# A change to a kernel

A Trainium2 kernel in raw Bass. Each change is traced through the code before it is run; then its result is given, and at the end why.

## The inputs

From the reference program:

~~~python
D_MODEL = 2048
BATCH = 1
SEQ = 512
DEPTH = 2
GRID_W = 64
CTX_LEN = 256
HEAD_DIM = 128
HALF_DIM = HEAD_DIM // 2
AXIS_FREQS = HEAD_DIM // 4
ROPE_THETA = 10000.0
N_HEADS_A = 8
N_KV_A = 2
N_HEADS_B = 8
N_KV_B = 2
G_A = N_HEADS_A // N_KV_A
G_B = N_HEADS_B // N_KV_B
Q_BLOCK = 128
WINDOW = 128
BAND = Q_BLOCK + 2 * WINDOW
ATTN_SCALE = HEAD_DIM ** -0.5
NEG_INF = -1e30
Q_W = (N_HEADS_A + N_HEADS_B) * HEAD_DIM
KV_A_W = N_KV_A * HEAD_DIM
KV_B_W = N_KV_B * HEAD_DIM
KV_W = 2 * KV_A_W + 2 * KV_B_W
ATTN_WIDTH = Q_W
EVEN_IN = Q_W + KV_W + ATTN_WIDTH
POOL_WIDTH = D_MODEL
POOL_SIZES = (2, 4, 8, 16)
N_POOL_GROUPS = len(POOL_SIZES)
POOL_GROUP = POOL_WIDTH // N_POOL_GROUPS
ODD_IN = 2 * POOL_WIDTH
EPS = 1e-6
N_EVEN = (DEPTH + 1) // 2
N_ODD = DEPTH // 2
DEPTH_2 = 1
SB_HEADS = D_MODEL // (2 * HEAD_DIM)
RET_HEADS = D_MODEL // (2 * HEAD_DIM)
SB_WIDTH = SB_HEADS * HEAD_DIM
RET_WIDTH = RET_HEADS * HEAD_DIM
MIX_WIDTH = SB_WIDTH + RET_WIDTH
RET_CHUNK = 128
def setup_inputs(seed=0):
    out = dict(first_inputs(seed))
    for name, value in second_inputs(seed + 1).items():
        if name != "x":
            out[name + "_2"] = value
    return out
def setup_inputs(seed=0):
    import zlib
    import numpy as np
    out = dict(_drawn_inputs(seed))
    spreads = {}
    factors = {'ev_pre_g': 2.772,
     'ev_post_g': 3.002,
     'ev_q_norm': 8.0,
     'ev_k_norm': 8.0,
     'ev_sink': 8.0,
     'od_post_g': 3.659,
     'norm_gain_2': 4.48,
     'sb_q_gain_2': 8.0,
     'sb_k_gain_2': 8.0,
     'ret_norm_gain_2': 8.0}
    for name, (base, spread) in spreads.items():
        noise = np.random.default_rng([zlib.crc32(name.encode()), seed]).standard_normal(out[name].shape)
        drawn = base * np.exp(spread * noise) if base else spread * noise
        out[name] = __import__('jax').numpy.asarray(drawn.astype(out[name].dtype))
    for name, factor in factors.items():
        out[name] = (out[name] * factor).astype(out[name].dtype)
    return out
~~~

## The kernel

This version passes the check below. Parts that the changes do not touch are left out, as marked.

~~~python
from contextlib import ExitStack
import concourse.bass as bass
from concourse import mybir
F32 = mybir.dt.float32
F32R = mybir.dt.float32r
ALU = mybir.AluOpType
ACT = mybir.ActivationFunctionType
AX_X = mybir.AxisListType.X
P = 128
D = 2048
KT = 16
SEQ = 512
CTX = 256
EPS = 1e-6
# ... lines 15 to 31 left out
    def up(self, *keys, by=1):
        self.n += by
        for k in keys:
            self.value[k] = self.n
        return self.sem, by
class Count:
    def then_inc(self, sem, by):
        return self
# ... lines 40 to 46 left out
    def wait_ge(self, sig, key):
        if self.real:
            v = sig.value[key]
            if v > self.past.get(sig.sem.name, 0):
                self.o.wait_ge(sig.sem, v)
                self.past[sig.sem.name] = v
# ... lines 53 to 55 left out
def build(nc, ctx, T, out):
# ... lines 57 to 61 left out
    def place(name, shape, dt, at=None):
# ... lines 63 to 71 left out
    HLO, _ = place("HLO", [P, KT, SEQ], F32R)
    Y, y0 = place("Y", [P, KT, SEQ], F32)
    CT, _ = place("CT", [P, KT, CTX], F32, y0)
    CLO, _ = place("CLO", [P, KT, CTX], F32R, y0)
    CHI, _ = place("CHI", [P, KT, CTX], F32R, y0 + 4 * KT * CTX)
    XN = [place(f"XN{i}", [P, D], F32, h0 + 4 * i * D)[0] for i in range(6)]
    LATE = [place(f"LATE{i}", [P, 4, 256], F32, h0 + 4 * SEQ * (KT + 8 + 2 * i))[0] for i in range(4)]
    NR, NS = 3, 3
# ... lines 80 to 85 left out
    SQ2 = [place(f"SQ{i}", [P, SEQ], F32)[0] for i in range(2)]
    TM, _ = place("TM", [P, SEQ], F32)
    TY, _ = place("TY", [P, SEQ], F32)
    TT_, _ = place("TT", [P, SEQ], F32)
    DUMP, _ = place("DUMP", [P, D], F32, d0)
    RB, _ = place("RB", [P, 6, P], F32, d0 - 2048)
    IDN, _ = place("IDN", [P, P], F32)
    ONE, _ = place("ONE", [P, P], F32)
    CS, _ = place("CS", [P, SEQ], F32)
    SN, _ = place("SN", [P, SEQ], F32)
    MK, _ = place("MK", [P, 3, P], F32)
    COL, _ = place("COL", [P, 304], F32)
    MOD, _ = place("MOD", [P, 3, 48], F32)
    MODX, _ = place("MODX", [P, 32], F32)
    SC, _ = place("SC", [P, 48], F32)
    SM, _ = place("SM", [P, 64], F32)
    s0 = top[0]
    room = end - 32 - s0
    def scratch(name, shape, dt, off):
        size = 4
        for s in shape[1:]:
            size *= s
        assert off + size <= room, (name, off, size, room)
        return place(name, shape, dt, s0 + off)[0]
    K1 = 1024
# ... lines 111 to 114 left out
    PT = scratch("PT", [P, 6, SEQ], F32, 30 * K1)
    QR = scratch("QR", [P, 2, SEQ], F32, 42 * K1)
    MORE = [scratch(f"MORE{i}", [P, 4, 256], F32, 32 * K1 + i * 4 * K1) for i in range(2)]
# ... lines 118 to 124 stand in the diff
    PLO = scratch("PLO", [P, 4, SEQ], F32R, 26112 + 8192)
    RC = scratch("RC", [P, SEQ], F32, 26112 + 16384)
    Q2 = [scratch(f"Q2{i}", [P, 2, SEQ], F32, i * 4 * K1) for i in range(2)]
# ... lines 128 to 134 left out
    WB = [scratch(f"WB{i}", [P, SEQ], F32, 38 * K1 + i * 2 * K1) for i in range(2)]
    TA = [scratch(f"TA{i}", [P, SEQ], F32, 42 * K1 + i * 2 * K1) for i in range(2)]
    TRIR = scratch("TRIR", [P, P], F32R, 46 * K1)
# ... lines 138 to 143 stand in the diff
    G = [[bank("G0"), bank("G1")], [bank("G2"), bank("G3")]]
    S = bank("S", 1024)
    TB = bank("TB")
    OB = bank("OB")
# ... lines 148 to 151 left out
    par, sel, cst, rope, tri, spill, rcd, dkd = map(sig, ("par", "sel", "cst", "rope", "tri", "spill", "rc", "dk"))
    xnd = [sig(f"xn{i}") for i in range(6)]
    back = [sig(f"back{i}") for i in range(4)]
    outd = [sig(f"out{i}") for i in range(4)]
    sigs = raw + mraw + [par, sel, cst, rope, tri, spill, rcd, dkd] + xnd + back + outd
    def on_chip(*names):
        made = [sig(n) for n in names]
        sigs.extend(made)
        return made
    p_col, p_xt, p_stat, p_row, p_cols, p_gemm, p_red, p_score, p_turn, p_pv = on_chip(
        "p_col", "p_xt", "p_stat", "p_row", "p_cols", "p_gemm", "p_red", "p_score", "p_turn", "p_pv")
    p_z, p_cum, p_sv, p_out = on_chip("p_z", "p_cum", "p_sv", "p_out")
    a_intro, a_whi, a_xt, a_sq, a_rs, a_row, a_h, a_ev, a_exp, a_turn, a_silu, a_sqy = on_chip(
        "a_intro", "a_whi", "a_xt", "a_sq", "a_rs", "a_row", "a_h", "a_ev", "a_exp", "a_turn", "a_silu", "a_sqy")
    a_ph, a_st, a_out, a_sum = on_chip("a_ph", "a_st", "a_out", "a_sum")
# ... lines 167 to 174 stand in the diff
    def f(t):
        return t.bitcast(F32)
    def weight(w, n0, nk=KT, k0=0):
        return [w[(k0 + c) * P:(k0 + c + 4) * P, n0:n0 + 256].rearrange("(t p) n -> p t n", p=P)
                for c in range(0, nk, 4)]
    def out_units(w):
        a, b = weight(w, 0), weight(w, 256)
        return [a[:3] + b[:3] + a[3:] + b[3:]] + [weight(w, 256 * i) for i in range(2, 8)]
# ... lines 183 to 202 stand in the diff
    chunks = [c for u in units for c in u]
    first_chunk = [0]
    for u in units:
# ... lines 206 to 217 left out
    mod_jobs = ([("ev", T["ev_mod_w"][0], nb, 0, 0, 160) for nb in range(16, 24)]
                + [("od", T["od_mod_w"][0], nb, 1, 0, 208) for nb in range(24)]
# ... lines 220 to 226 stand in the diff
        return h >= 8
    def kv_of(h):
        return h // 4 if h < 8 else 2 + (h - 8) // 4
    def score_jobs(h, qt):
# ... lines 231 to 234 left out
        lo = 512 - n * P
# ... lines 236 to 238 left out
    def make_plan():
        todo = []
        background = []
        gates = [[], []]
        at = {"load": 0, "split": 0, "use": 0, "unit": 0, "pair": 0}
# ... lines 244 to 246 left out
        def put(*stage):
            todo.append(stage)
# ... lines 249 to 252 left out
        def split_next():
            put("split", at["split"])
            at["split"] += 1
            load_next()
        def step(gens):
            for g in list(gens):
                if next(g, False) is False and g in background:
                    background.remove(g)
        def finish(g):
            if g in background:
                for _ in g:
                    pass
                background.remove(g)
# ... lines 266 to 272 stand in the diff
            at["pair"] += n // 8 + 1
            for c in range(n):
                i = at["use"]
                at["use"] += 1
                while at["split"] <= i:
                    split_next()
# ... lines 279 to 287 stand in the diff
                for nt in range(2):
# ... lines 289 to 295 stand in the diff
            def work(u, i, c, last):
                uu, k0 = TWO[c]
                pair = (first + uu) % 2
                if c == 3:
                    gated(pair)
                if c == 6:
# ... lines 302 to 308 stand in the diff
            def work(u, i, c, last):
                for t in range(tiles):
# ... lines 311 to 339 left out
        mods = mod_stream()
# ... lines 341 to 406 left out
        for nt in range(2):
# ... lines 408 to 410 left out
        task = chain([norm_rope(("k", 0), True), norm_rope(("kc", 0), True),
                      norm_rope(("k", 1), True), norm_rope(("kc", 1), True)])
        background.append(task)
        u, pair = gemm("hc", 1)
        finish(task)
        for nt in range(2):
            put("k_copy", 1, nt, pair, u)
        task = chain([norm_rope(("k", 2), False), norm_rope(("k", 3), False)])
        background.append(task)
        pair = at["pair"] % 2
# ... lines 421 to 472 left out
        task = None
        for p in range(8):
# ... lines 475 to 481 left out
            task = pair_task(p)
            background.append(task)
        h_unit = u
        def project_out(layer, h_unit):
# ... lines 486 to 492 left out
            for k in range(12):
                put("y_split", layer, k, h_unit)
            u, first = gemm_two(layer, tail)
# ... lines 496 to 524 stand in the diff
                yield
        need_mods(7)
# ... lines 527 to 533 stand in the diff
            yield
            yield
# ... lines 536 to 547 left out
        def pool_product(g):
            mix_last[g] = at["unit"] + 1
            for uu in range(2):
                u, pair = gemm("p", g)
                for nt in range(2):
                    gated(0)
                    gated(1)
# ... lines 555 to 567 stand in the diff
            for uu in range(2):
                u, pair = gemm("h", 2)
                silu(2, 4 * g + 2 * uu, pair, u)
        h_unit = u
        finish(task)
        pool_product(3)
        need_mods(8 + 23)
# ... lines 575 to 581 stand in the diff
            while events:
                for stage in events.pop(t, []):
# ... lines 584 to 612 left out
        def ret_task(n):
# ... lines 614 to 632 left out
                events.setdefault(t + 15, []).append(("rt_norm", h))
            for _ in timed(events):
# ... lines 635 to 644 stand in the diff
            for i in range(2):
                put("v3_copy", n, i, pair, u)
            if task is not None:
                finish(task)
            task = sb_task(n) if n < 4 else ret_task(n)
# ... lines 650 to 652 left out
        h_unit = u
        need_mods(8 + 24 + 23)
        project_out(3, h_unit)
        for _ in write_out(3):
# ... lines 657 to 661 left out
        what, n = key
# ... lines 663 to 679 left out
    def operand(kind, layer, k):
        if kind == "p":
            return PHI[:, k, :], PLO[:, k, :], (v_pool, (layer, "lo", 3))
        if kind == "y":
            return HHI[:, k, :], HLO[:, k, :], (v_ysp, (layer, k))
        return HHI[:, k, :], HLO[:, k, :], ((v_h, ("x", k)) if layer == 1 else (v_tile, (layer, k)))
# ... lines 686 to 688 left out
        lo, hi, cur, sh = 1, 544, 1, 1
        for _ in range(level):
# ... lines 691 to 721 left out
    def pool_program(e):
        def add(o, a, b):
            return e.o.tensor_tensor(o, a, b, ADD)
        def scratch_free(layer):
            if layer == 1:
                e.wait_ge(p_pv, 15)
            elif layer == 2:
                e.wait_ge(p_gemm, ("mix", 3))
                e.wait_ge(v_pool, (3, "lo", 3))
            else:
                e.wait_ge(p_sv, (15, "end"))
                e.wait_ge(v_gate, (3, 15))
# ... lines 734 to 737 left out
        for stage, *a in plan:
            if stage == "x_spill":
                q, i = a
                e.wait_ge(p_row, i)
                if q == 0:
                    e.wait_ge(a_xt, (5, 3))
                    e.wait_ge(v_xt, (5, 2))
                e.o.dma_start(XS.ap()[:, 4 * q:4 * q + 4, :], XR[:, 4 * q:4 * q + 4, :]).then_inc(
                    *spill.up((1, q), *([1] if q == 3 else []), by=16))
            elif stage == "x_back":
                layer, q = a
                scratch_free(layer)
# ... lines 750 to 765 stand in the diff
                    e.wait_ge(v_ux, (layer, k, 1))
# ... lines 767 to 786 stand in the diff
            elif stage == "pool_level":
                g, level = a
                cur, nxt, lo, hi, sh = level_of(g, level)
                if level:
                    e.wait_ge(g_pool, (g, level - 1))
                else:
                    e.wait_ge(v_pool, (g, "pairs"))
# ... lines 794 to 822 left out
    def act_program(e):
        sq = [None, None]
        chain = None
        ls = [None, None]
        cum = None
        def af(o, i, fn, bias=0.0, scale=1.0):
            return e.o.activation(o, i, fn, bias=bias, scale=scale)
        def cp(o, i, scale=1.0):
            return e.o.activation(o, i, ACT.Copy, scale=scale)
        def rstd(key, stat, n, bank, count):
            e.wait_ge(p_stat, stat)
            e.wait_ge(v_intro, "eps")
            if chain:
                e.wait_ge(*chain)
            af(TY[:, 0:n], bank, ACT.Ln, SM[:, 50:51], 1.0 / count).then_inc(*a_rs.up((key, 1)))
            e.wait_ge(a_rs, (key, 1))
            af(TY[:, 0:n], TY[:, 0:n], ACT.Exp, 0.0, -0.5).then_inc(*a_rs.up((key, 2)))
# ... lines 840 to 852 left out
        for stage, *a in plan:
# ... lines 854 to 975 left out
            elif stage == "silu_b":
                layer, k, pair, nt, u = a
                e.wait_ge(v_silu, (layer, k, "log"))
                af(SQ2[0][:, :], SQ2[0][:, :], ACT.Exp).then_inc(*a_silu.up((layer, k, 4)))
            elif stage == "y_split":
                layer, k, hu = a
                e.wait_ge(v_gate, (layer, k))
                e.wait_ge(p_gemm, (hu, 1))
                cp(HHI[:, k, :], Y[:, k, :]).then_inc(*a_h.up(("y", layer, k)))
            elif stage == "o_copy":
# ... lines 986 to 1018 stand in the diff
                    e.wait_ge(v_tile, (layer, k, "scaled"))
                    e.wait_ge(p_gemm, (hu, 1))
# ... lines 1021 to 1030 stand in the diff
                cp(UP[0][:, j, 16:528], G[pair][nt][:, :]).then_inc(*a_ev.up(("u", g, j)))
            elif stage == "pool_split":
                g, j = a
                e.wait_ge(v_pool, (g, "mean"))
                if g:
                    e.wait_ge(p_gemm, ("mix", g - 1))
                cp(PHI[:, j, :], UP[pooled_in(g)][:, j, 16:528]).then_inc(*a_ph.up((g, j)))
            elif stage == "tables3":
                e.wait_ge(tri, "sb")
                cp(TRIR[:, :], MK[:, 0, :]).then_inc(*a_intro.up("tri"))
# ... lines 1041 to 1048 stand in the diff
                    *a_ev.up((what + "3", 2 * n + nt)))
            elif stage == "v3_copy":
                n, i, pair, u = a
                e.wait_ge(p_gemm, (u, 1))
                if n >= 2:
                    e.wait_ge(p_sv, (2 * n - 3, "end"))
                cp(V2[n % 2][:, 2 * i:2 * i + 2, :], G[pair][i][:, :].rearrange("p (t n) -> p t n", t=2)).then_inc(
                    *a_ev.up(("v3", n, i)))
            elif stage == "turn3":
                (what, h), half = a
                chain = v_nr, ((what + "3", h), "end" if half else "cross")
# ... lines 1060 to 1112 left out
    def dve_program(e):
        sq = [None, None]
        turned = None
        def tt(o, a, b, op):
            return e.o.tensor_tensor(o, a, b, op)
        def ts(o, a, s1, s2, op0, op1=None):
            return e.o.tensor_scalar(o, a, s1, s2, op0, op1) if op1 else e.o.tensor_scalar(o, a, s1, None, op0)
        def stt(o, a, s, b, op0, op1):
            return e.o.scalar_tensor_tensor(out=o, in0=a, scalar=s, in1=b, op0=op0, op1=op1)
        def rstd(key, n, bank, count):
            t, y = TT_[:, 0:n], TY[:, 0:n]
            e.wait_ge(a_rs, (key, 1))
            ts(TM[:, 0:n], bank, 1.0 / count, EPS, MUL, ADD).then_inc(*v_rs.up((key, 1)))
            e.wait_ge(a_rs, (key, 2))
            tt(t, y, y, MUL).then_inc(*v_rs.up((key, 2)))
            e.wait_ge(v_rs, (key, 2))
            stt(t, t, -0.5, TM[:, 0:n], MUL, MUL).then_inc(*v_rs.up((key, 3)))
            e.wait_ge(v_rs, (key, 3))
            stt(y, t, 1.5, y, ADD, MUL).then_inc(*v_rs.up((key, 4)))
# ... lines 1132 to 1145 left out
        for stage, *a in plan:
# ... lines 1147 to 1154 left out
            elif stage == "x_rstd":
                m, y, t, r = RS[:, 12:18], RS[:, 6:12], RS[:, 18:24], RS[:, 24:30]
                e.wait_ge(a_sum, 5)
                ts(m, RS[:, 0:6], 1.0 / D, EPS, MUL, ADD).then_inc(*v_rs.up(("in", 1)))
                e.wait_ge(a_rs, ("in", 2))
                tt(t, y, y, MUL).then_inc(*v_rs.up(("in", 2)))
                e.wait_ge(v_rs, ("in", 2))
                stt(t, t, -0.5, m, MUL, MUL).then_inc(*v_rs.up(("in", 3)))
# ... lines 1163 to 1168 stand in the diff
                e.wait_ge(p_xt, "cast")
                e.o.tensor_copy(TY[:, :], TB[:, :]).then_inc(*v_xt.up("cast"))
            elif stage == "row_cols":
# ... lines 1172 to 1335 left out
            elif stage == "y_split":
                layer, k, hu = a
                e.wait_ge(a_h, ("y", layer, k))
                tt(HLO[:, k, :], Y[:, k, :], f(HHI[:, k, :]), SUB).then_inc(*v_ysp.up((layer, k)))
            elif stage == "o_copy":
                layer, k, pair, nt, u, done = a
                if layer == 3:
                    e.wait_ge(p_gemm, done)
                    e.wait_ge(v_mod, 55)
                    e.wait_ge(v_ysp, (3, 15))
# ... lines 1346 to 1384 stand in the diff
                    e.wait_ge(a_h, ("t", layer, j))
                    stt(HLO[:, j, :], SQ2[j % 2][:, :], MOD[:, layer - 1, j:j + 1], f(HHI[:, j, :]), ADD,
                        SUB).then_inc(*v_tile.up((layer, j)))
                    sq[j % 2] = v_tile, (layer, j)
            elif stage == "pool_first":
                g, = a
                e.wait_ge(a_ev, ("u", g, 3))
# ... lines 1392 to 1499 left out
            elif stage == "x_out":
                q, i = a
                if i % 2:
# ... lines 1503 to 1507 left out
                    e.o.tensor_copy(XO[i][:, :], OB[:, :]).then_inc(*v_out.up((q, i)))
    def pe_program(e):
        tb, ob = (v_intro, "sink"), None
        gf = [[None, None], [None, None]]
        sf = [None, None]
        def mm(o, l, r, start, stop):
# ... lines 1514 to 1519 stand in the diff
            return mm(o, wl, hi, False, stop)
        e.wait_ge(cst, "cst")
# ... lines 1522 to 1526 left out
        for stage, *a in plan:
# ... lines 1528 to 1604 left out
            elif stage == "mm":
# ... lines 1606 to 1609 left out
                for j in (2 * jj, 2 * jj + 1):
# ... lines 1611 to 1616 left out
                    if kind == "hc":
                        e.wait_ge(v_h, ("c", k))
                        if k == 0 and nt == 0:
                            e.wait_ge(*ob)
                        t = split_mm(OB[:, nt * CTX:(nt + 1) * CTX], wh[:, j, cols], wl[:, j, cols], CHI[:, k, :],
                                     CLO[:, k, :], k == 0 and nt == 0, last and j == 3)
                    if j == 3 and (nt or last):
                        named = ([i] if nt else []) + ([(u, nt)] if last else [])
                        if kind == "p" and nt and u == mix_last[layer]:
# ... lines 1626 to 1638 stand in the diff
                    t = split_mm(G[pair][nt][:, :], wh[:, j, cols], wl[:, j, cols], hi, lo, k == 0, k == 15)
                    if k == 15 or nt and j == 3:
                        t.then_inc(*p_gemm.up(*([i] if nt and j == 3 else []),
                                              *([(u, "two", uu, nt)] if k == 15 else [])))
            elif stage == "mt":
# ... lines 1644 to 1648 left out
                for j in range(4):
                    k = 4 * c + j
                    if t_ < 4:
                        cols = slice(t_ * P, t_ * P + P)
                        hi, lo = HHI[:, k, cols], HLO[:, k, cols]
                        ready, key = operand("h", layer, k)[2]
                    else:
                        cols = slice((t_ - 4) * P, (t_ - 4) * P + P)
                        hi, lo = CHI[:, k, cols], CLO[:, k, cols]
# ... lines 1658 to 1710 left out
            elif stage == "turn":
# ... lines 1712 to 1719 left out
                if part:
                    ob = a_turn, (h, qt, part)
                else:
                    tb = a_turn, (h, qt, part)
# ... lines 1724 to 1733 left out
            elif stage == "gate":
                ob = v_gate, (1, a[0])
            elif stage == "silu_b":
                layer, k, pair, nt, u = a
                gf[pair][nt] = v_silu, (layer, k)
            elif stage == "o_copy":
# ... lines 1740 to 1775 stand in the diff
                gf[pair][i] = a_ev, ("v3", n, i)
            elif stage in ("st_z", "rt_z"):
                h, kt = a
                c0, b, i = kt * P, h // 2 % 2, h % 2
                e.wait_ge(*sf[kt % 2])
# ... lines 1781 to 1861 left out
    sq = np.stack([np.eye(P), np.ones((P, P))]).astype(f4)
# ... lines 1863 to 1905 left out
~~~

## The check

Each version is built for the chip and then run in the instruction-level simulator with its race detector on. The run must end, and the outputs must be finite and agree with the reference within bounds. A version can fail by a data race, a semaphore race, a deadlock, NaN or inf, wrong values, a read of memory that it has not written, or a refusal by the build. The simulator fills memory that was never written with NaN and refuses most reads of bytes that still belong to an earlier tile.

## Change 1, to the kernel above

~~~diff
--- before.py
+++ after.py
@@ -118,7 +118,9 @@
     ROW = [scratch(f"ROW{i}", [P, 256], F32, 40 * K1 + i * K1) for i in range(2)]
     RS = scratch("RS", [P, 32], F32, 44 * K1)
     SC32 = scratch("SC32", [P, KT, 32], F32, 42 * K1)
-    SACC = scratch("SACC", [P, SEQ], F32, 44 * K1)
+    YSQ = [scratch(f"YSQ{i}", [P, SEQ], F32, 32 * K1 + i * 2 * K1) for i in range(2)]
+    XY = [scratch(f"XY{i}", [P, SEQ], F32, 36 * K1 + i * 2 * K1) for i in range(2)]
+    SUMS = [scratch(f"SUM{i}", [P, SEQ], F32, 40 * K1 + i * 2 * K1) for i in range(3)]
     XR = scratch("XR", [P, KT, SEQ], F32, 0)
     UP = [scratch(f"UP{i}", [P, 4, 544], F32, i * 8704) for i in range(3)]
     PHI = scratch("PHI", [P, 4, SEQ], F32R, 26112)
@@ -138,6 +140,8 @@
     ONER = scratch("ONER", [P, P], F32R, 46 * K1 + 512)
     XO = [scratch(f"XO{i}", [P, SEQ], F32, 32 * K1 + i * 2 * K1) for i in range(4)]
     LS2 = [LS, LSB]
+    SQ4 = SQ2 + [TM, TT_]
+    ROOT1, ROOT2, NORM2 = COL[:, 12:16], COL[:, 32:36], COL[:, 36:40]
     OFF = {3: 0, 2: 128, 1: 384, 0: 768}
     def bank(name, n=512):
         return ctx.enter_context(nc.psum_tensor(name, [P, n], F32))
@@ -167,8 +171,8 @@
     v_intro, v_wlo, v_xt, v_rs, v_xn, v_cols, v_h, v_acc, v_mod, v_nr, v_sm, v_gate, v_silu = on_chip(
         "v_intro", "v_wlo", "v_xt", "v_rs", "v_xn", "v_cols", "v_h", "v_acc", "v_mod", "v_nr", "v_sm", "v_gate",
         "v_silu")
-    v_ysp, v_ux, v_tile, v_pool, v_res, v_st, v_out = on_chip(
-        "v_ysp", "v_ux", "v_tile", "v_pool", "v_res", "v_st", "v_out")
+    v_ysp, v_ux, v_tile, v_pool, v_res, v_st, v_out, v_xy = on_chip(
+        "v_ysp", "v_ux", "v_tile", "v_pool", "v_res", "v_st", "v_out", "v_xy")
     g_sum, g_ux, g_pad, g_pool = on_chip("g_sum", "g_ux", "g_pad", "g_pool")
     XS = nc.dram_tensor("x_spill", [P, KT, SEQ], F32)
     MUL, ADD, SUB, MAX, MIN = ALU.mult, ALU.add, ALU.subtract, ALU.max, ALU.min
@@ -183,20 +187,26 @@
     def pool_units(g):
         return [weight(T["od_pool_w"][0, g], 0, 4), weight(T["od_pool_w"][0, g], 256, 4)]
     ev_w, od_w, w2 = T["ev_w_in"][0], T["od_w_in"][0], T["w_in_2"][0]
-    first_k, first_v = weight(ev_w, 2048), weight(ev_w, 2304)
-    units = [[c for kv in zip(first_k, first_v) for c in kv], weight(ev_w, 2560), weight(ev_w, 2816)]
+    def both(w, n0, n1):
+        return [c for two in zip(weight(w, n0), weight(w, n1)) for c in two]
+    units = [both(ev_w, 2048, 2304), weight(ev_w, 2560), weight(ev_w, 2816)]
     for p in range(8):
         units += [weight(ev_w, 3072 + 256 * p), weight(ev_w, 256 * p)]
     units += out_units(T["ev_w_out"][0])
     for g in range(4):
-        units += [weight(od_w, 512 * g), weight(od_w, 512 * g + 256)]
-        if g:
+        if g == 0:
+            units += [both(od_w, 0, 256)]
+        else:
+            units += [weight(od_w, 512 * g), weight(od_w, 512 * g + 256)]
             units += pool_units(g - 1)
         units += [weight(od_w, 2048 + 512 * g), weight(od_w, 2048 + 512 * g + 256)]
     units += pool_units(3)
     units += out_units(T["od_w_out"][0])
     for p in range(4):
-        units += [weight(w2, 1024 * i + 256 * p) for i in range(4)]
+        if p == 0:
+            units += [both(w2, 0, 1024), weight(w2, 2048), weight(w2, 3072)]
+        else:
+            units += [weight(w2, 1024 * i + 256 * p) for i in range(4)]
     for p in range(4):
         units += [weight(w2, 4096 + 1024 * i + 256 * p) for i in range(4)]
     units += out_units(T["w_out_2"][0])
@@ -220,7 +230,7 @@
                 + [("w2", T["w_ada_2"][0], nb, 2, 32, 256) for nb in range(24)])
     TWO = [(0, 0), (0, 4), (0, 8), (1, 0), (1, 4), (1, 8), (0, 12), (1, 12)]
     def added_by_pool(k):
-        return (k % 8 in (0, 2, 4, 6, 7) or k % 4 == 1) and k < 14
+        return k > 1
     def x_done(layer, k):
         return (g_ux, (layer, k)) if added_by_pool(k) else (v_ux, (layer, k, 2))
     def banded(h):
@@ -266,7 +276,7 @@
         def gated(pair):
             while gates[pair]:
                 finish(gates[pair].pop())
-        def unit(work):
+        def unit(work, quiet=False):
             u = at["unit"]
             at["unit"] += 1
             n = len(units[u])
@@ -279,9 +289,10 @@
                 work(u, i, c, c == n - 1)
                 while at["split"] < min(i + NS, len(chunks)):
                     split_next()
-                step([mods])
+                if not (quiet and c >= n - 2):
+                    step([mods])
             return u
-        def gemm(kind, layer):
+        def gemm(kind, layer, quiet=False):
             pair = at["pair"] % 2
             gated(pair)
             def work(u, i, c, last):
@@ -289,7 +300,28 @@
                     for jj in range(2):
                         put("mm", kind, layer, u, i, c, nt, jj, pair, last)
                         step(background)
-            return unit(work), pair
+            return unit(work, quiet), pair
+        def gemm_dual(layer, tiles):
+            first = at["pair"] % 2
+            gated(0)
+            gated(1)
+            u = at["unit"]
+            at["unit"] += 1
+            at["pair"] += 2
+            for c in range(8):
+                i = at["use"]
+                at["use"] += 1
+                while at["split"] <= i:
+                    split_next()
+                for jj in range(2):
+                    for nt in range(2):
+                        put("mm2", "h", layer, u, i, c % 2, c // 2 * 4, nt, jj, (first + c) % 2)
+                    next(tiles, None)
+                while at["split"] < min(i + NS, len(chunks)):
+                    split_next()
+            for _ in tiles:
+                pass
+            return u, first
         def gemm_two(layer, tail):
             first = at["pair"] % 2
             gated(first)
@@ -302,7 +334,7 @@
                     tail()
                 for nt in range(2):
                     for jj in range(2):
-                        put("mm2", layer, u, i, uu, k0, nt, jj, pair)
+                        put("mm2", "y", layer, u, i, uu, k0, nt, jj, pair)
                         step(background)
             return unit(work), first
         def gemm_tok(layer, tiles, pair):
@@ -496,29 +528,47 @@
             for uu in range(2):
                 for nt in range(2):
                     put("o_copy", layer, 2 * uu + nt, (first + uu) % 2, nt, u, (u, "two", uu, nt))
+            more = products(layer, range(4), 3)
             for uu in range(2, 8):
-                if layer == 3 and uu % 2 == 0:
-                    background.append(write_out(uu // 2 - 1))
-                u, pair = gemm("y", layer)
+                if layer == 3:
+                    if uu % 2 == 0:
+                        background.append(write_out(uu // 2 - 1))
+                else:
+                    background.append(more)
+                u, pair = gemm("y", layer, uu == 7 and layer < 3)
+                finish(more)
                 for nt in range(2):
-                    put("o_copy", layer, 2 * uu + nt, pair, nt, u, (u, nt))
-            if layer < 3:
-                put("o_rstd", layer)
+                    k = 2 * uu + nt
+                    put("o_copy", layer, k, pair, nt, u, (u, nt))
+                    if layer < 3 and k >= 14:
+                        put("o_more", layer, k)
+                more = products(layer, (2 * uu, 2 * uu + 1), 3)
             return u
+        def products(layer, tiles, apart):
+            for k in tiles:
+                for _ in range(apart):
+                    yield
+                put("o_more", layer, k)
+                if k == 13:
+                    for _ in range(7):
+                        yield
+                    put("o_sums", layer)
         def next_layer(layer, h_unit):
-            for k in range(0, KT, 2):
-                for k2 in ([0, 1, 2, 3] if k == 0 else [k + 2, k + 3] if k + 2 < KT else []):
-                    put("x_add", layer - 1, k2)
-                put("x_square", layer, k)
-            put("x_keep", layer)
-            put("h_rstd", layer)
-            def rest():
-                for k in range(5, KT + 1):
+            put("o_rstd", layer - 1)
+            put("n_rstd", layer)
+            put("x_add", layer - 1, 0)
+            put("x_add", layer - 1, 1)
+            put("x_add", layer - 1, 2)
+            def tiles():
+                for k in range(KT + 1):
+                    if k + 3 < KT:
+                        put("x_add", layer - 1, k + 3)
+                        if k % 4 == 0:
+                            put("x_keep", layer, k // 4)
                     put("tile", layer, k, h_unit)
-                    yield
-            for k in range(5):
-                put("tile", layer, k, h_unit)
-            background.append(rest())
+                    if k > 3:
+                        yield
+            return gemm_dual(layer, tiles())
         def write_out(q):
             for i in range(4):
                 put("x_out", q, i)
@@ -527,7 +577,7 @@
         put("gate_gain", 1)
         h_unit = project_out(1, h_unit)
         need_mods(8 + 15)
-        next_layer(2, h_unit)
+        first_unit = next_layer(2, h_unit)
         put("pads")
         def pool_group(g):
             put("pool_first", g)
@@ -555,13 +605,17 @@
                     put("mix_gate", g, 2 * uu + nt, pair, nt, u)
         task = None
         for g in range(4):
-            for uu in range(2):
-                u, pair = gemm("h", 2)
-                if task is not None:
+            if g == 0:
+                u, first = first_unit
+                for uu in range(2):
+                    for nt in range(2):
+                        put("u_copy", 0, 2 * uu + nt, (first + uu) % 2, nt, (u, "two", uu, nt))
+            else:
+                for uu in range(2):
+                    u, pair = gemm("h", 2)
                     finish(task)
-                for nt in range(2):
-                    put("u_copy", g, 2 * uu + nt, pair, nt, u)
-            if g:
+                    for nt in range(2):
+                        put("u_copy", g, 2 * uu + nt, pair, nt, (u, nt))
                 pool_product(g - 1)
             task = pool_group(g)
             background.append(task)
@@ -575,7 +629,7 @@
         put("gate_gain", 2)
         h_unit = project_out(2, h_unit)
         need_mods(8 + 24 + 15)
-        next_layer(3, h_unit)
+        first_unit = next_layer(3, h_unit)
         put("tables3")
         def timed(events):
             t = 0
@@ -635,10 +689,15 @@
                 yield
         task = None
         for n in range(8):
-            for what in "qk":
-                u, pair = gemm("h", 3)
-                for nt in range(2):
-                    put("qk_copy", what, n, nt, pair, u)
+            for x, what in enumerate("qk"):
+                if n == 0:
+                    u, first = first_unit
+                    for nt in range(2):
+                        put("qk_copy", what, n, nt, (first + x) % 2, (u, "two", x, nt))
+                else:
+                    u, pair = gemm("h", 3)
+                    for nt in range(2):
+                        put("qk_copy", what, n, nt, pair, (u, nt))
             pair = at["pair"] % 2
             gated(pair)
             u = gemm_tok(3, 4, pair)
@@ -750,16 +809,20 @@
                 e.wait_ge(spill, layer)
                 e.o.dma_start(XR[:, 4 * q:4 * q + 4, :], XS.ap()[:, 4 * q:4 * q + 4, :]).then_inc(
                     *back[q].up(layer, by=16))
-            elif stage == "o_copy":
-                layer, k, pair, nt, u, done = a
-                if layer < 3 and k < 14:
-                    e.wait_ge(a_sqy, (layer, k))
-                    if k == 0:
-                        scratch_free(layer)
-                        e.o.tensor_copy(SACC[:, :], SQ2[0][:, :]).then_inc(*g_sum.up((layer, k)))
-                    else:
-                        e.wait_ge(g_sum, (layer, k - 1))
-                        add(SACC[:, :], SACC[:, :], SQ2[nt][:, :]).then_inc(*g_sum.up((layer, k)))
+            elif stage == "o_more":
+                layer, k = a
+                if 0 < k < 14:
+                    scratch_free(layer)
+                    for x, (name, ready, key) in enumerate((("y", a_sqy, (layer, k)), ("b", v_xy, (layer, k)),
+                                                            ("c", a_sq, ("e", layer, k)))):
+                        tile = (SQ4[k % 4], XY[k % 2], YSQ[k % 2])[x]
+                        e.wait_ge(ready, key)
+                        if k == 1:
+                            old = (SQ4[0], XY[0], YSQ[0])[x]
+                        else:
+                            old = SUMS[x]
+                            e.wait_ge(g_sum, (layer, k - 1, name))
+                        add(SUMS[x][:, :], old[:, :], tile[:, :]).then_inc(*g_sum.up((layer, k, name)))
             elif stage == "x_add":
                 layer, k = a
                 if added_by_pool(k):
@@ -767,20 +830,21 @@
                     e.wait_ge(back[k // 4], layer)
                     add(Y[:, k, :], Y[:, k, :], XR[:, k, :]).then_inc(*g_ux.up((layer, k)))
             elif stage == "x_keep":
-                layer, = a
-                e.wait_ge(g_ux, (layer - 1, 13))
-                e.wait_ge(v_ux, (layer - 1, 15, 2))
-                for q in range(4):
-                    e.wait_ge(back[q], layer - 1)
-                e.o.dma_start(XS.ap(), Y[:, :, :]).then_inc(*spill.up(layer, by=16))
+                layer, q = a
+                e.wait_ge(g_ux, (layer - 1, 4 * q + 3))
+                if q == 0:
+                    e.wait_ge(v_ux, (layer - 1, 1, 2))
+                e.wait_ge(back[q], layer - 1)
+                e.o.dma_start(XS.ap()[:, 4 * q:4 * q + 4, :], Y[:, 4 * q:4 * q + 4, :]).then_inc(
+                    *spill.up((layer, q), *([layer] if q == 3 else []), by=16))
             elif stage == "pads":
-                e.wait_ge(g_ux, (1, 13))
-                e.wait_ge(v_ux, (1, 15, 2))
+                e.wait_ge(g_ux, (1, 15))
+                e.wait_ge(v_ux, (1, 1, 2))
                 for i in range(3):
                     e.o.memset(UP[i][:, :, :], 0.0).then_inc(*g_pad.up(i))
             elif stage == "pool_first":
                 g, = a
-                e.wait_ge(v_ux, (1, 15, 2))
+                e.wait_ge(g_ux, (1, 15))
                 if g:
                     e.wait_ge(v_pool, (g - 1, "rc"))
                 e.o.dma_start(RC[:, :], T["t_rcnt"][g]).then_inc(*rcd.up(g, by=16))
@@ -986,33 +1050,49 @@
                 layer, k, pair, nt, u, done = a
                 if layer < 3:
                     e.wait_ge(p_gemm, done)
-                    e.wait_ge(*sq[nt])
-                    af(SQ2[nt][:, :], G[pair][nt][:, :], ACT.Square).then_inc(*a_sqy.up((layer, k)))
-                    sq[nt] = (g_sum, (layer, k)) if k < 14 else (p_stat, ("o", layer, k))
+                    if k >= 4:
+                        e.wait_ge(g_sum, (layer, max(k - 4, 1), "y"))
+                    elif k < 2:
+                        e.wait_ge(*sq[k])
+                    else:
+                        e.wait_ge(v_ysp, (layer, 15))
+                    af(SQ4[k % 4][:, :], G[pair][nt][:, :], ACT.Square).then_inc(*a_sqy.up((layer, k)))
+                    if k % 4 < 2:
+                        sq[k % 4] = g_sum, (layer, max(k, 1), "y")
                     e.wait_ge(v_ysp, (layer, 15))
                     e.wait_ge(v_intro, ("gate", layer))
                     cp(Y[:, k, :], G[pair][nt][:, :], MOD[:, layer - 1, 32 + k:33 + k]).then_inc(
                         *a_ev.up(("o", layer, k)))
+            elif stage == "o_more":
+                layer, k = a
+                e.wait_ge(a_ev, ("o", layer, k))
+                if k >= 2:
+                    e.wait_ge(g_sum, (layer, max(k - 2, 1), "c"))
+                elif layer == 1:
+                    e.wait_ge(p_pv, 15)
+                else:
+                    e.wait_ge(p_gemm, ("mix", 3))
+                    e.wait_ge(v_pool, (3, "lo", 3))
+                af(YSQ[k % 2][:, :], Y[:, k, :], ACT.Square).then_inc(*a_sq.up(("e", layer, k)))
             elif stage == "o_rstd":
                 layer, = a
-                rstd(("o", layer), ("o", layer, 15), SEQ, OB[:, :], D)
-            elif stage == "x_square":
-                layer, k = a
-                for x in range(2):
-                    t = ((SQ2[0], SQ2[1]), (TM, TT_))[k // 2 % 2][x]
-                    e.wait_ge(*x_done(layer - 1, k + x))
-                    if k >= 4:
-                        e.wait_ge(p_stat, ("n", layer, k - 4))
-                    elif k == 2:
-                        e.wait_ge(v_rs, (("o", layer - 1), 4))
-                    else:
-                        e.wait_ge(*sq[x])
-                    af(t[:, :], Y[:, k + x, :], ACT.Square).then_inc(*a_sq.up(("n", layer, k + x)))
-                sq[:] = [(p_stat, ("n", layer, k))] * 2
-                chain = p_stat, ("n", layer, k)
-            elif stage == "h_rstd":
+                e.wait_ge(p_stat, ("o", layer, 15))
+                af(COL[:, 4:8], OB[:, 0:4], ACT.Ln, SM[:, 50:51], 1.0 / D).then_inc(*a_rs.up((("o", layer), 1)))
+                e.wait_ge(a_rs, (("o", layer), 1))
+                af(COL[:, 4:8], COL[:, 4:8], ACT.Exp, 0.0, -0.5).then_inc(*a_rs.up((("o", layer), 2)))
+                e.wait_ge(p_xt, ("r1", layer))
+                if chain:
+                    e.wait_ge(*chain)
+                cp(TY[:, :], TB[:, :]).then_inc(*a_xt.up(("r1", layer)))
+            elif stage == "n_rstd":
                 layer, = a
-                rstd(("n", layer), ("n", layer, 14), SEQ, OB[:, :], D)
+                e.wait_ge(v_rs, (("n", layer), "sum"))
+                af(COL[:, 24:28], NORM2, ACT.Ln, SM[:, 50:51], 1.0 / D).then_inc(*a_rs.up((("n", layer), 1)))
+                e.wait_ge(a_rs, (("n", layer), 1))
+                af(COL[:, 24:28], COL[:, 24:28], ACT.Exp, 0.0, -0.5).then_inc(*a_rs.up((("n", layer), 2)))
+                e.wait_ge(p_xt, ("r2", layer))
+                cp(TT_[:, :], S[:, 0:512]).then_inc(*a_xt.up(("r2", layer)))
+                chain = v_ux, (layer - 1, 15, 1)
             elif stage == "tile":
                 layer, k, hu = a
                 if k < KT:
@@ -1021,10 +1101,9 @@
                     e.o.activation(HHI[:, k, :], SQ2[k % 2][:, :], ACT.Identity,
                                    bias=MOD[:, layer - 1, k:k + 1]).then_inc(*a_h.up(("t", layer, k)))
                     sq[k % 2] = v_tile, (layer, k)
-                chain = v_tile, (layer, k - 1 if k else 0)
             elif stage == "u_copy":
-                g, j, pair, nt, u = a
-                e.wait_ge(p_gemm, (u, nt))
+                g, j, pair, nt, done = a
+                e.wait_ge(p_gemm, done)
                 e.wait_ge(g_pad, 2)
                 if g:
                     e.wait_ge(v_pool, (g - 1, "lo", 3))
@@ -1041,8 +1120,8 @@
                 e.wait_ge(*x_done(2, 15))
                 cp(ONER[:, :], ONE[:, :]).then_inc(*a_intro.up("one"))
             elif stage == "qk_copy":
-                what, n, nt, pair, u = a
-                e.wait_ge(p_gemm, (u, nt))
+                what, n, nt, pair, done = a
+                e.wait_ge(p_gemm, done)
                 if n >= 2:
                     e.wait_ge(p_sv, (2 * n - 3, "end"))
                 cp((Q2 if what == "q" else K2)[n % 2][:, nt, :], G[pair][nt][:, :]).then_inc(
@@ -1163,6 +1242,8 @@
                 e.wait_ge(v_rs, ("in", 3))
                 stt(r, t, 1.5, y, ADD, MUL).then_inc(*v_rs.up(("in", 4)))
                 e.wait_ge(v_rs, ("in", 4))
+                e.wait_ge(v_intro, "sc")
+                e.o.tensor_copy(NORM2, RS[:, 2:6]).then_inc(*v_rs.up(("in", "kept")))
                 for n in range(6):
                     ts(RB[:, n, :], ONE[:, :], RS[:, 24 + n:25 + n], None, MUL).then_inc(*v_xn.up(n))
             elif stage == "x_cast":
@@ -1346,39 +1427,75 @@
                     e.wait_ge(back[k // 4], 3)
                     stt(Y[:, k, :], G[pair][nt][:, :], MOD[:, 2, 32 + k:33 + k], XR[:, k, :], MUL, ADD).then_inc(
                         *v_res.up(k))
+                elif k % 4 < 2:
+                    sq[k % 4] = g_sum, (layer, max(k, 1), "y")
+            elif stage == "o_more":
+                layer, k = a
+                e.wait_ge(a_ev, ("o", layer, k))
+                e.wait_ge(back[k // 4], layer)
+                if k >= 2:
+                    e.wait_ge(g_sum, (layer, max(k - 2, 1), "b"))
+                elif layer == 1:
+                    e.wait_ge(p_pv, 15)
+                else:
+                    e.wait_ge(p_gemm, ("mix", 3))
+                    e.wait_ge(v_pool, (3, "lo", 3))
+                tt(XY[k % 2][:, :], Y[:, k, :], XR[:, k, :], MUL).then_inc(*v_xy.up((layer, k)))
             elif stage == "o_rstd":
                 layer, = a
-                rstd(("o", layer), SEQ, OB[:, :], D)
+                m, y, t = COL[:, 0:4], COL[:, 4:8], COL[:, 8:12]
+                e.wait_ge(p_stat, ("o", layer, 15))
+                ts(m, OB[:, 0:4], 1.0 / D, EPS, MUL, ADD).then_inc(*v_rs.up((("o", layer), 1)))
+                e.wait_ge(a_rs, (("o", layer), 2))
+                tt(t, y, y, MUL).then_inc(*v_rs.up((("o", layer), 2)))
+                e.wait_ge(v_rs, (("o", layer), 2))
+                stt(t, t, -0.5, m, MUL, MUL).then_inc(*v_rs.up((("o", layer), 3)))
+                e.wait_ge(v_rs, (("o", layer), 3))
+                stt(ROOT1, t, 1.5, y, ADD, MUL).then_inc(*v_rs.up((("o", layer), 4)))
+            elif stage == "n_rstd":
+                layer, = a
+                m, y, t = COL[:, 20:24], COL[:, 24:28], COL[:, 28:32]
+                e.wait_ge(p_stat, ("m", layer))
+                e.wait_ge(v_rs, (("o", layer - 1), 4))
+                tt(t, S[:, 520:524], ROOT1, MUL).then_inc(*v_rs.up((("n", layer), "yy")))
+                e.wait_ge(v_rs, (("n", layer), "yy"))
+                stt(t, S[:, 516:520], 2.0, t, MUL, ADD).then_inc(*v_rs.up((("n", layer), "xy")))
+                e.wait_ge(v_rs, (("n", layer), "xy"))
+                tt(t, t, ROOT1, MUL).then_inc(*v_rs.up((("n", layer), "added")))
+                e.wait_ge(v_rs, (("n", layer), "added"))
+                tt(NORM2, NORM2, t, ADD).then_inc(*v_rs.up((("n", layer), "total")))
+                e.wait_ge(v_rs, (("n", layer), "total"))
+                ts(NORM2, NORM2, 0.0, None, MAX).then_inc(*v_rs.up((("n", layer), "sum")))
+                e.wait_ge(v_rs, (("n", layer), "sum"))
+                ts(m, NORM2, 1.0 / D, EPS, MUL, ADD).then_inc(*v_rs.up((("n", layer), 1)))
+                e.wait_ge(a_rs, (("n", layer), 2))
+                tt(t, y, y, MUL).then_inc(*v_rs.up((("n", layer), 2)))
+                e.wait_ge(v_rs, (("n", layer), 2))
+                stt(t, t, -0.5, m, MUL, MUL).then_inc(*v_rs.up((("n", layer), 3)))
+                e.wait_ge(v_rs, (("n", layer), 3))
+                stt(ROOT2, t, 1.5, y, ADD, MUL).then_inc(*v_rs.up((("n", layer), 4)))
+                e.wait_ge(v_mod, (23, 47)[layer - 2])
+                g = MOD[:, layer - 1, 16:32]
+                gain = COL[:, 80:96] if layer == 2 else COL[:, 112:128]
+                stt(g, g, 1.0, gain, ADD, MUL).then_inc(*v_intro.up(("gain", layer)))
             elif stage == "x_add":
                 layer, k = a
-                e.wait_ge(v_rs, (("o", layer), 4))
-                e.wait_ge(a_ev, ("o", layer, k))
+                e.wait_ge(a_xt, ("r1", layer))
+                e.wait_ge(a_sq, ("e", layer, k))
+                e.wait_ge(v_xy, (layer, k))
                 tt(Y[:, k, :], Y[:, k, :], TY[:, :], MUL).then_inc(*v_ux.up((layer, k, 1)))
                 if not added_by_pool(k):
                     e.wait_ge(v_ux, (layer, k, 1))
                     e.wait_ge(back[k // 4], layer)
                     tt(Y[:, k, :], Y[:, k, :], XR[:, k, :], ADD).then_inc(*v_ux.up((layer, k, 2)))
-            elif stage == "x_square":
-                layer, k = a
-                if k:
-                    t, t2 = ((SQ2[0], SQ2[1]), (TM, TT_))[k // 2 % 2]
-                    e.wait_ge(a_sq, ("n", layer, k + 1))
-                    tt(t[:, :], t[:, :], t2[:, :], ADD).then_inc(*v_ux.up(("n", layer, k)))
-                sq[:] = [(p_stat, ("n", layer, k))] * 2
-            elif stage == "h_rstd":
-                layer, = a
-                rstd(("n", layer), SEQ, OB[:, :], D)
-                e.wait_ge(v_mod, (23, 47)[layer - 2])
-                g = MOD[:, layer - 1, 16:32]
-                gain = COL[:, 80:96] if layer == 2 else COL[:, 112:128]
-                stt(g, g, 1.0, gain, ADD, MUL).then_inc(*v_intro.up(("gain", layer)))
             elif stage == "tile":
                 layer, k, hu = a
                 if k < KT:
-                    e.wait_ge(v_rs, (("n", layer), 4))
+                    e.wait_ge(a_xt, ("r2", layer))
                     e.wait_ge(v_intro, ("gain", layer))
                     e.wait_ge(*sq[k % 2])
-                    stt(SQ2[k % 2][:, :], Y[:, k, :], MOD[:, layer - 1, 16 + k:17 + k], TY[:, :], MUL,
+                    e.wait_ge(*x_done(layer - 1, k))
+                    stt(SQ2[k % 2][:, :], Y[:, k, :], MOD[:, layer - 1, 16 + k:17 + k], TT_[:, :], MUL,
                         MUL).then_inc(*v_tile.up((layer, k, "scaled")))
                 if k > 0:
                     j = k - 1
@@ -1514,6 +1631,11 @@
             return e.o.matmul(o, l, r, start=start, stop=stop, skip_group_check=True)
         def tr(o, i):
             return e.o.transpose(o, i, IDN[:, :])
+        def token_sums(x, tile, start):
+            for n in range(4):
+                o = OB[:, n:n + 1] if x == 0 else S[:, 512 + 4 * x + n:513 + 4 * x + n]
+                t = mm(o, tile[:, n * P:(n + 1) * P], ONE[:, 0:1], start and n == 0, True)
+            return t
         def split_mm(o, wh, wl, hi, lo, start, stop):
             mm(o, wh, hi, start, False)
             mm(o, wh, lo, False, False)
@@ -1626,13 +1748,13 @@
                             named.append(("mix", layer))
                         t.then_inc(*p_gemm.up(*named))
             elif stage == "mm2":
-                layer, u, i, uu, k0, nt, jj, pair = a
+                kind, layer, u, i, uu, k0, nt, jj, pair = a
                 wh, wl = WHI[i % NS], WLO[i % NS]
                 cols = slice(nt * P, nt * P + P)
                 e.wait_ge(v_wlo, i)
                 for j in (2 * jj, 2 * jj + 1):
                     k = k0 + j
-                    hi, lo, (ready, key) = operand("y", layer, k)
+                    hi, lo, (ready, key) = operand(kind, layer, k)
                     e.wait_ge(ready, key)
                     if k == 0:
                         e.wait_ge(*gf[pair][nt])
@@ -1740,36 +1862,47 @@
                 layer, k, pair, nt, u, done = a
                 gf[pair][nt] = (a_ev, ("o", layer, k)) if layer < 3 else (v_res, k)
                 if layer < 3 and k >= 14:
-                    if k == 14:
-                        e.wait_ge(g_sum, (layer, 13))
-                        e.wait_ge(*ob)
-                        mm(OB[:, :], ONE[:, :], SACC[:, :], True, False)
                     e.wait_ge(a_sqy, (layer, k))
-                    mm(OB[:, :], ONE[:, :], SQ2[nt][:, :], False, k == 15).then_inc(*p_stat.up(("o", layer, k)))
+                    token_sums(0, SQ4[k % 4], False).then_inc(*p_stat.up(("o", layer, k)))
+            elif stage == "o_sums":
+                layer, = a
+                e.wait_ge(*ob)
+                e.wait_ge(*sf[1])
+                for x, name in enumerate("ybc"):
+                    e.wait_ge(g_sum, (layer, 13, name))
+                    token_sums(x, SUMS[x], x < 2)
+            elif stage == "o_more":
+                layer, k = a
+                if k >= 14:
+                    e.wait_ge(v_xy, (layer, k))
+                    token_sums(1, XY[k % 2], False)
+                    e.wait_ge(a_sq, ("e", layer, k))
+                    token_sums(2, YSQ[k % 2], False).then_inc(*p_stat.up(*([("m", layer + 1)] if k == 15 else [])))
             elif stage == "o_rstd":
-                ob = v_rs, (("o", a[0]), 1)
-            elif stage == "x_square":
-                layer, k = a
-                t, t2 = ((SQ2[0], SQ2[1]), (TM, TT_))[k // 2 % 2]
-                if k == 0:
-                    e.wait_ge(a_sq, ("n", layer, 0))
-                    e.wait_ge(*ob)
-                    mm(OB[:, :], ONE[:, :], t[:, :], True, False)
-                    e.wait_ge(a_sq, ("n", layer, 1))
-                    mm(OB[:, :], ONE[:, :], t2[:, :], False, False).then_inc(*p_stat.up(("n", layer, k)))
-                else:
-                    e.wait_ge(v_ux, ("n", layer, k))
-                    mm(OB[:, :], ONE[:, :], t[:, :], False, k == 14).then_inc(*p_stat.up(("n", layer, k)))
-            elif stage == "h_rstd":
-                ob = v_rs, (("n", a[0]), 1)
+                layer, = a
+                e.wait_ge(v_rs, (("o", layer), 4))
+                e.wait_ge(*tb)
+                for n in range(4):
+                    t = tr(TB[:, n * P:(n + 1) * P], ROOT1[:, n:n + 1].to_broadcast([P, P]))
+                t.then_inc(*p_xt.up(("r1", layer)))
+                tb = a_xt, ("r1", layer)
+                ob = v_rs, (("o", layer), 4)
+            elif stage == "n_rstd":
+                layer, = a
+                e.wait_ge(v_rs, (("n", layer), 4))
+                e.wait_ge(*sf[0])
+                for n in range(4):
+                    t = tr(S[:, n * P:(n + 1) * P], ROOT2[:, n:n + 1].to_broadcast([P, P]))
+                t.then_inc(*p_xt.up(("r2", layer)))
+                sf = [(a_xt, ("r2", layer)), (v_rs, (("n", layer), "xy"))]
             elif stage == "u_copy":
-                g, j, pair, nt, u = a
+                g, j, pair, nt, done = a
                 gf[pair][nt] = a_ev, ("u", g, j)
             elif stage == "mix_gate":
                 g, j, pair, nt, u = a
                 gf[pair][nt] = v_gate, (2, 4 * g + j)
             elif stage == "qk_copy":
-                what, n, nt, pair, u = a
+                what, n, nt, pair, done = a
                 gf[pair][nt] = a_ev, (what + "3", 2 * n + nt)
             elif stage == "v3_copy":
                 n, i, pair, u = a
~~~

### Trace

1. The hunks, in order.
 - Scratch: `SACC` goes. `YSQ` (32K to 36K), `XY` (36K to 40K) and three `SUMS` (40K to 46K) come.
 - Aliases: `SQ4 = SQ2 + [TM, TT_]`, and `ROOT1`, `ROOT2`, `NORM2` in `COL`.
 - New semaphore `v_xy`.
 - Weight order: `both` interleaves the first two units of layers 2 and 3.
 - `added_by_pool` becomes `k > 1`.
 - Plan: `quiet`, `gemm_dual`, a `kind` for `mm2`, `products`, a new `next_layer`, new keys for `u_copy` and `qk_copy`.
 - Pool: three running sums, `x_keep` per quarter, new `pads` waits.
 - ACT: `SQ4` squares, `YSQ`, new `o_rstd` and `n_rstd`.
 - DVE: `NORM2` kept, `XY` products, `o_rstd`, `n_rstd`, new waits in `x_add` and `tile`.
 - PE: `token_sums` into `OB` columns 0 to 3 and `S` columns 516 to 523, and broadcast transposes into `TB` and `S`.

2. Scratch bytes. `XR` is 16*512*4 = 32768 bytes and ends at 32K, where `YSQ` begins. `SUMS[2]` ends at 46K, where `TRIR` begins. In layer 1 the overlapped tiles are `PT` (30K to 42K) and `QR` (42K to 46K). ACT and DVE wait `p_pv, 15` at k=0, and Pool has `scratch_free(1)`. In layer 2 the overlapped tiles are `PHI` (to 34304), `PLO` (34304 to 42496) and `RC`. The waits `("mix", 3)` and `(3, "lo", 3)` come first. `MORE` at 32K also overlaps `PT`, but its uses are left out. Nothing printed clashes.

3. `SQ4` reuse. At k=4 ACT waits `max(0,1)` = `(layer,1,"y")`, the add that reads both `SQ4[0]` and `SQ4[1]`. At k=5 it waits 1, at k=6 it waits 2, and at k=13 it waits 9. k=14 writes `TM` and waits 10, and k=15 writes `TT_` and waits 11. Each wait is the add that last read that tile. `YSQ` and `XY` at k=2 and k=3 wait for sum 1, and at k=15 for 13. All match.

4. Plan timing of `products`. The first generator takes four products at four steps each, and a four-chunk `gemm` gives 16 steps. `finish(more)` precedes `o_copy` 4, so sum 1 is queued on Pool before ACT waits for it. In the last `gemm`, products 12 and 13 land at steps 4 and 8 and `o_sums` at step 15, in chunk 3. `quiet` suppresses mod steps after chunks 2 and 3, so no mod stage falls between `o_sums` and `o_more` 15 there. `need_mods(8 + 15)` now precedes `o_rstd`. Whether anything is still pending there, and which bank it uses, is in left-out lines.

5. PSUM accumulation. In `OB` only n=0 of x=0 has start, which clears the bank's bits, so columns 1 to 3 overwrite and later calls add. In the second bank of `S`, x=1 n=0 starts and x=2 does not, so columns 520 to 523 overwrite cleared bits. `skip_group_check=True` is present. k=14 and k=15 are added without start. The sums are complete at `("o",layer,15)` and `("m",layer+1)`.

6. Algebra. |x + rY|² = |x|² + r(2x·Y + r|Y|²). DVE forms yy*r, then 2*xy plus that, then times r, then adds into `NORM2`. `NORM2` starts as `RS[:, 2:6]`, the raw sums for four x tiles if the first two are context. Each `tensor_tensor` has one PSUM input. The values look right.

7. `gemm_dual`. Chunk c carries unit c%2 and k0 = 4*(c//2), matching `both`. c=0 uses k 0 to 3, c=1 the same k for the other pair, and c=7 uses k 12 to 15. The key `[i]` falls on nt=1, j=3 of jj=1, the last matmul of the chunk. Could a split block the tiles? After chunk c, tile stages up to 2c+5 are queued. The split of chunk c+2 waits for chunk c-1, which needs stage 4*((c-1)//2)+4 at most. For c=7 that is 16, and all stages are queued by then. No cycle appears.

8. `x_add`, `x_keep`, `tile`. Tile k waits `x_done`: Pool for k>1, DVE's second increment for 0 and 1. `x_keep` q=0 follows x_add 3 and q=3 follows x_add 15, each waiting `g_ux` 4q+3. `XS` is not overwritten before `back[q]` of the previous layer. `pads` waits `(1,15)` on Pool and `(1,1,2)` on DVE, so `XR` has no readers left.

9. `o_rstd`, removed waits. The old DVE `rstd` began with `e.wait_ge(a_rs, (key, 1))` and only then ran `ts(TM[:, 0:n], bank, ...)`, so ACT's `Ln` read of the bank had completed first. The new DVE stage has `e.wait_ge(p_stat, ("o", layer, 15))` and then `ts(m, OB[:, 0:4], ...)`. ACT has the same wait and then `af(COL[:, 4:8], OB[:, 0:4], ACT.Ln, ...)`. Does anything order the two? DVE's next wait, `a_rs ..., 2`, comes after its read, and ACT waits for no DVE tick of this stage before `Ln`. Both start on one PE increment and read the same four columns of bank `OB`, on all 128 partitions. The Trainium skill's PSUM page says two engines on one bank and quadrant at once raise `PSUM_COLLISION`, ScalarE read with VectorE read included, and that the readers mostly get wrong data.

10. Can an earlier wait separate them? In layer 1 DVE's last work before this stage is `o_more` 15, on which PE's `("m", ...)` matmuls depend. The `("o",layer,15)` matmul may come before that product, so DVE may arrive a little later than ACT. That is timing only, and no semaphore holds either read. The contrast with `n_rstd` is telling: there `ts(m, NORM2, ...)` and ACT's `Ln` both read SBUF, where no such rule applies. The conflict stands in `OB`.

11. Other bank pairs. `S[:, 516:524]` is in the second bank, while the transposes write the first after `v_rs ..., 4`. `TB` is read by ACT after `("r1", layer)`. `TT_` is overwritten by ACT after `p_stat` `("o",layer,15)` was waited for. `TY` is rewritten after `chain`, set to `v_ux (layer-1,15,1)`, its last multiply. These are ordered.

12. Weighing. Layout, sums, algebra and the dual product hold in the printed lines. The one uncovered pair is the ACT and DVE read of `OB` in `o_rstd`, first met after the layer 1 projection. Neither engine waits for the other there. The forecast is a PSUM bank conflict reported as a race. The doubt is whether the detector counts two reads as a conflict, or only overlapping ones.

Verdict before the run: it fails with a data race (chance of passing: 30 in 100).

### Result

The version failed with a data race.

~~~text
PsumBankConflict: PSUM bank conflict (core 0): Activation READ(OB) and the earlier DVE READ(OB) both use PSUM bank 7, partitions 0-31, and nothing orders them: the earlier instruction is DVE instruction #1221 and engine Activation is only synchronized with DVE instructions through #1219.
Prior Instruction I-7728 : DVE TensorScalarPtr wait:S[s_p_stat]>=15 out=[dt.float32@COL_90_set:[[304, 128], [1, 4]]] in=[dt.float32@OB_set:[[512, 128], [1, 4]], 0.00048828125, 0.000001] op0=AluOpType.mult reverse0=False op1=AluOpType.add reverse1=False apply_transpose=False is_tensor_scalar_addr=False is_scalar_tensor_tensor=False is_tensor_tensor_scan=False negate_second_output=False  update:S[s_v_rs]++1
Current Instruction I-3236 : ACT Activation wait:S[s_p_stat]>=15 out=[dt.float32@COL_90_set+4:[[304, 128], [1, 4]]] in=[dt.float32@OB_set:[[512, 128], [1, 4]], dt.float32@SM_94_set+50:[[64, 128], [1, 1]], 0.00048828125, 0] func=ActivationFunctionType.Ln  update:S[s_a_rs]++1
~~~

## Trying a fix

Step 9 of the trace found this fault. Its two reads of `OB[:, 0:4]` are the message's DVE TensorScalarPtr, instruction #1221, and ACT's `Ln`, in bank 7. Both wait only for `s_p_stat` at 15, and ACT is synchronized with DVE only through #1219.

~~~diff
--- before.py
+++ after.py
@@ -1445,5 +1445,5 @@
                 layer, = a
                 m, y, t = COL[:, 0:4], COL[:, 4:8], COL[:, 8:12]
-                e.wait_ge(p_stat, ("o", layer, 15))
+                e.wait_ge(a_rs, (("o", layer), 1))
                 ts(m, OB[:, 0:4], 1.0 / D, EPS, MUL, ADD).then_inc(*v_rs.up((("o", layer), 1)))
                 e.wait_ge(a_rs, (("o", layer), 2))
~~~

DVE now reads `OB` only after ACT's `Ln` has completed, and that `Ln` waited for the last sum, so the matmuls stay covered. ACT waits for no DVE tick of this stage before `Ln`, so no cycle arises, and the same line serves layers 1 and 2. In `n_rstd` ACT's `Ln` reads SBUF, so the slip is not repeated there. The risk is a later fault, hidden so far, in the new sums, the dual product or their use of left-out lines. Chance of passing: 66 in 100.

The patched version passed the check.

The run confirms the cause and the forecast: the race is gone and no later fault showed. The patch cures the fault, though it was not run on a chip. It restores the order that the shared helper had and keeps every part of the change. It gives up only the overlap of the two `OB` reads, which no version may have. The printed lines show no other place to mend.

## Why change 1 failed

The deciding rule is on the Trainium skill's PSUM page, and the check applies it too: two engines on one bank and quadrant must be ordered, even when both only read.

Before the change, the wait `e.wait_ge(a_rs, (key, 1))` in DVE's `rstd` kept its bank read behind ACT's. On a chip (not run), the page measures overlapping ScalarE and VectorE reads as the collision error, mostly with wrong data, so harm is possible whenever the two overlap.

The trace in hindsight. The forecast was right. Step 9 decided it: it set the new DVE read beside the removed `a_rs` wait and found no tick between the two reads.

Step 4 miscounts. "four products at four steps each" is false: a generator's next yield falls in the same call as its put, so the products come at steps 4, 7, 10 and 13. "12 and 13 land at steps 4 and 8 and `o_sums` at step 15" should read 4, 7 and 14, which is still chunk 3. Step 6's "Each `tensor_tensor` has one PSUM input" is also false: only the first `tt` of `n_rstd` reads `S`. The other PSUM read there is the `stt` on `S[:, 516:520]`, and the remaining `tt` calls read SBUF alone. No instruction has two PSUM inputs, so the conclusion stands.

The result settles the doubt in step 12: two reads do count. Steps 2 and 4 leaned on left-out lines for `MORE` and the pending mod stages, and step 6 guessed which `RS` columns are context.

To carry over. When a shared helper that reads a PSUM bank on two engines is written out anew, check that the wait which put one engine's read after the other's is kept, or that another order takes its place; two engines' reads of one bank and quadrant that are released by one matmul increment, with nothing else to order them, conflict.
